# A change to a kernel

A Trainium2 kernel in raw Bass. Each change is traced through the code before it is run; then its result is given, and at the end why.

## The inputs

From the reference program:

~~~python
D_MODEL = 1024
BATCH = 1
SEQ = 512
DEPTH = 2
N_MIXERS = 4
HEAD_DIM = 64
ROPE_THETA = 500000.0
ROT_DIM = HEAD_DIM // 4
Q_BLOCK = 128
A_HEADS = 16
A_KV_HEADS = 4
A_WINDOW = 128
B_HEADS = 16
B_Q_RANK = 384
B_KV_RANK = 256
B_NOPE = 64
B_ROPE = 32
B_V = 64
C_HEADS = 16
C_KV_HEADS = 4
C_CMP_LEN = 32
C_CMP_STRIDE = 16
C_CMP_HIDDEN = 128
C_SEL_LEN = 64
C_N_SEL = 16
C_WINDOW = 512
D_HEADS = 8
D_SUB = 64
M_GROUPS = 4
M_PER_GROUP = 8
M_EXPERTS = M_GROUPS * M_PER_GROUP
M_TOPK = 2
M_HIDDEN = 512
LN_EPS = 1e-5
RMS_EPS = 1e-6
D_MIX = D_MODEL
N_GROUPS = 4
GROUP_WIDTH = D_MIX // N_GROUPS
N_HEADS_GROUP = GROUP_WIDTH // HEAD_DIM
CONF_KERNEL = 31
SHORT_KERNEL = 3
FFN_KERNEL = 3
D_FF = 2816
BLOCK_Q = 128
RET_CHUNK = 128
ROPE_BASE = 10000.0
NORM_EPS = 1e-6
N_IN_SLICES = 12
D_IN = N_IN_SLICES * GROUP_WIDTH
_drawn_inputs = setup_inputs
def setup_inputs(seed=0):
    out = dict(first_inputs(seed))
    for name, value in second_inputs(seed + 1).items():
        if name != "x":
            out[name + "_2"] = value
    return out
def setup_inputs(seed=0):
    import zlib
    import numpy as np
    out = dict(_drawn_inputs(seed))
    spreads = {}
    factors = {'b_q_norm': 7.01, 'b_kv_norm': 3.987, 'conf_dw_b_2': 2.848, 'conf_ln_b_2': 5.999}
    for name, (base, spread) in spreads.items():
        noise = np.random.default_rng([zlib.crc32(name.encode()), seed]).standard_normal(out[name].shape)
        drawn = base * np.exp(spread * noise) if base else spread * noise
        out[name] = jnp.asarray(drawn.astype(out[name].dtype))
    for name, factor in factors.items():
        out[name] = (out[name] * factor).astype(out[name].dtype)
    return out
~~~

## The kernel

This version passes the check below. Parts that the changes do not touch are left out, as marked.

~~~python
import math
from contextlib import ExitStack
import numpy as np
import concourse.bass as bass
from concourse import mybir
F32, BF16, I32, U32 = mybir.dt.float32, mybir.dt.bfloat16, mybir.dt.int32, mybir.dt.uint32
F32R = mybir.dt.float32r
ALU = mybir.AluOpType
ACT = mybir.ActivationFunctionType
AX = mybir.AxisListType
P = 128
SEQ = 512
D = 1024
NT = SEQ // P
ND = D // P
HD = 64
NEG = -1.0e30
DEPTH = 2
# ... lines 19 to 24 left out
SLOTS = 64
BELOW, WHOLE_PART = 63.0 / 128.0, 1.5 * 2.0 ** 23
MAX_BLOCKS = EXPERTS + SEQ * TOPK // SLOTS
COLS = MAX_BLOCKS + 2
MORE_COLS = COLS - (EXPERTS - 1)
# ... lines 30 to 32 left out
NO_ROW = 4096
GW = 256
N_SLICES = 12
# ... lines 36 to 41 left out
SB_HEADS = RET_HEADS = 4
C_ID, C_ONE, C_TRISB, C_TRIRANK, C_BLK, C_RA, C_RB, C_RR = range(0, 1024, 128)
C_I32 = 1024
# ... lines 45 to 51 stand in the diff
def rotation(half, starts):
    r = np.zeros((P, P), np.float32)
    for s in starts:
# ... lines 55 to 61 left out
    for st in starts:
# ... lines 63 to 65 left out
def constants():
    i = np.arange(P)
    c = np.zeros((P, C_END), np.float32)
    c[:, C_ID:C_ID + P] = np.eye(P)
# ... lines 70 to 72 left out
    c[:, C_BLK:C_BLK + P] = (i[:, None] // HD == i[None, :] // HD) / float(HD)
    c[:, C_RA:C_RA + P] = rotation(8, [0, 64])
    c[:, C_RB:C_RB + P] = rotation(16, [0, 32, 64, 96])
    c[:, C_RR:C_RR + P] = rotation(32, [0, 64])
    c[:, C_I32:C_I32 + 32] = np.arange(32)
# ... lines 78 to 83 stand in the diff
    f = np.float32
    inv_a = 1.0 / (f(500000.0) ** (np.arange(8, dtype=f) * f(2.0 / 16)))
    inv_b = 1.0 / (f(500000.0) ** (np.arange(16, dtype=f) * f(2.0 / 32)))
# ... lines 87 to 92 left out
class Stage:
    def __init__(self, nc, name):
        self.nc, self.name, self.ctx, self.sem_ctx, self.sems = nc, name, ExitStack(), ExitStack(), []
    def sem(self, name):
        self.sems.append(self.sem_ctx.enter_context(self.nc.semaphore(f"{self.name}_{name}")))
        return self.sems[-1]
    def sb(self, name, shape, dt=F32):
        return self.ctx.enter_context(self.nc.sbuf_tensor(f"{self.name}_{name}", shape, dt))
# ... lines 101 to 103 left out
class Link:
    def __init__(self, eng, sem):
        self.eng, self.sem, self.n = eng, sem, 0
    def __call__(self, ins):
        self.n += 1
        ins.then_inc(self.sem, 1)
        self.eng.wait_ge(self.sem, self.n)
def each(instructions):
    return list(instructions)[-1]
def wait_then_tick(eng, sem, value, tick):
    eng.wait_ge(sem, value)
    eng.sem_inc(tick, 1)
class Core:
    def __init__(self, nc, a, out):
        self.nc, self.a, self.out, self.stale = nc, a, out, []
        self.resid = nc.alloc_sbuf_tensor("resid", [P, NT, D], F32)
        self.cst = nc.alloc_sbuf_tensor("cst", [P, C_END], F32)
# ... lines 121 to 124 left out
        self.ps = nc.alloc_psum_tensor("ps", [P, 8, 512], F32)
        self.gain_in, self.summed, self.added = (nc.alloc_semaphore(n) for n in ("gain_in", "summed", "added"))
# ... lines 127 to 129 left out
        for st in self.stale:
# ... lines 131 to 136 left out
        for st in self.stale:
# ... lines 138 to 142 left out
    def const(self, at, n=P):
# ... lines 144 to 151 left out
class Split:
    def __init__(self, st, name, shape):
        self.hi, self.lo = st.sb(name + "_hi", shape, F32R), st.sb(name + "_lo", shape, F32R)
def split_matmul(pe, out, stationary, moving, first, last):
    pe.matmul(out, stationary[0], moving[0], start=first, stop=False)
    pe.matmul(out, stationary[0], moving[1], start=False, stop=False)
    return pe.matmul(out, stationary[1], moving[0], start=False, stop=last)
class Plan:
    def __init__(self, k, name, at):
        self.nc, self.name, self.at = k.nc, name, at
    def put(self, name, kb, shape, dt=F32):
        end = int(kb * 1024) + math.prod(shape[1:]) * (2 if dt == BF16 else 4)
        assert int(kb * 1024) % 32 == 0 and self.at + end <= self.nc.sbuf_usable_end, (name, self.at + end)
        return self.nc.alloc_sbuf_tensor_at(f"{self.name}_{name}", shape, dt, offset=self.at + int(kb * 1024))
# ... lines 166 to 168 left out
        out, at = [], int(kb * 1024)
# ... lines 170 to 173 left out
class Routing:
    def __init__(self, st, plan, hT, in_blk_kb, in_slot_kb, le_kb, xs_kb, first_kb, then_kb):
        self.hT = hT
        self.in_blk = plan.put("in_blk", in_blk_kb, [P, 8, 5, COLS], BF16)
        self.in_slot = plan.put("in_slot", in_slot_kb, [P, 8, SLOTS], BF16)
# ... lines 179 to 186 stand in the diff
        (self.gl, self.gm, self.gi, self.ge, self.gs, self.gw, self.gf, self.ohg, self.picked, self.el, self.em, self.ei,
         self.ratio, self.den, self.ef, self.oh, self.oht, self.nb, self.ends, self.rank_f, self.blk_f, self.slot_f, self.base_f,
         self.tok, self.wt, self.rest, self.wb, self.exp_f) = plan.row(then_kb, [
# ... lines 190 to 192 left out
            ("ratio", [P, NT], f), ("den", [P, NT], f), ("ef", [P, TOPK, NT], f), ("oh", [P, 8, EXPERTS], b), ("oht", [P, 8, EXPERTS], f),
            ("nb", [P, EXPERTS], f), ("ends", [P, 1 + EXPERTS], f), ("rank_f", [P, 8], f), ("blk_f", [P, 8], f), ("slot_f", [P, 8], f), ("base_f", [P, 8], f), ("tok", [P, 8], f), ("wt", [P, TOPK, NT], f),
# ... lines 195 to 202 stand in the diff
            sp.dma_start(self.w[:, :, n:n + m], k.a[g][layer].rearrange("(j p) c -> p j c", p=P)).then_inc(self.w_in, 16)
    def logits(self, k, pe, t):
# ... lines 205 to 212 left out
    def rank_and_list(self, k, pe):
        pe.wait_ge(self.chosen, 2)
        for a in range(8):
            ins = pe.matmul(k.ps[:, 2, 0:32], k.rankb[:, 1, :], self.oh[:, a, :], start=a == 0, stop=a == 7)
        ins.then_inc(self.ranked, 1)
# ... lines 218 to 221 left out
        ins.then_inc(self.ranked, 1)
        pe.wait_ge(self.laid, 1)
        for h in range(2):
# ... lines 225 to 231 stand in the diff
            for a in range(8):
                ins = pe.matmul(k.ps[SLOTS * h:SLOTS * h + SLOTS, 7, 0:3 * COLS], self.in_slot[:, a, :], self.in_blk[:, a, 1:4, :].rearrange("p a b -> p (a b)"),
                                start=a == 0, stop=a == 7)
        ins.then_inc(self.listed, 1)
    def exps(self, act):
        act.wait_ge(self.shifted, 2)
        act.activation(self.ge[:, :, :], self.ge[:, :, :], ACT.Exp).then_inc(self.expd, 1)
        act.wait_ge(self.ratioed, 2)
        act.activation(self.ratio[:, :], self.ratio[:, :], ACT.Exp).then_inc(self.expd, 1)
    def clear_choice(self, dve, link):
        link(dve.memset(self.gl[:, :, :], NEG))
        link(dve.memset(self.start[:, 0:1], float(EXPERTS)))
    def choose(self, k, dve, link, tiles):
        x = self
        ts, n = slice(tiles[0], tiles[-1] + 1), len(tiles)
# ... lines 247 to 252 left out
        dve.tensor_tensor(x.ge[:, ts, :], x.gl[:, ts, 0:GROUPS], x.gm[:, ts, 0:1].to_broadcast([P, n, GROUPS]), ALU.subtract).then_inc(x.shifted, 1)
        link(dve.tensor_copy(x.gf[:, ts], x.gi[:, ts, 0]))
        link(dve.tensor_tensor(x.ohg[:, ts, :], k.cst[:, C_I32:C_I32 + GROUPS].unsqueeze(1).to_broadcast([P, n, GROUPS]),
                               x.gf[:, ts].unsqueeze(2).to_broadcast([P, n, GROUPS]), ALU.is_equal))
# ... lines 257 to 261 left out
        dve.tensor_tensor(x.ratio[:, ts], x.em[:, ts, 1], x.em[:, ts, 0], ALU.subtract).then_inc(x.ratioed, 1)
# ... lines 263 to 266 left out
        each(dve.tensor_copy(oh[:, :, t, :], oht[:, :, t, :]) for t in tiles).then_inc(x.chosen, 1)
# ... lines 268 to 271 left out
    def lay(self, k, dve, link, r):
        x = self
        dve.wait_ge(x.ranked, 1)
# ... lines 275 to 277 left out
        link(dve.tensor_tensor_scan(x.end, k.const(C_ONE, 32), x.nb[:, :], float(EXPERTS), ALU.mult, ALU.add))
        big = x.big[:, :, :]
        dve.wait_ge(x.ranked, 2)
# ... lines 281 to 284 left out
        link(dve.tensor_scalar(x.blk_f[:, :], x.rank_f[:, :], 1.0 / SLOTS, -BELOW, ALU.mult, ALU.add))
        link(dve.tensor_scalar(x.blk_f[:, :], x.blk_f[:, :], WHOLE_PART, -WHOLE_PART, ALU.add, ALU.add))
        link(dve.scalar_tensor_tensor(x.slot_f[:, :], x.blk_f[:, :], -float(SLOTS), x.rank_f[:, :], ALU.mult, ALU.add))
        link(dve.scalar_tensor_tensor(x.base_f[:, :], x.blk_f[:, :], -1.0, x.base_f[:, :], ALU.add, ALU.add))
        link(dve.scalar_tensor_tensor(x.blk_f[:, :], x.blk_f[:, :], float(SLOTS), x.ef[:, :, :].rearrange("p c t -> p (c t)"), ALU.mult, ALU.add))
        link(dve.tensor_tensor(x.blk_f[:, :], x.blk_f[:, :], x.base_f[:, :], ALU.min))
        link(dve.tensor_tensor(x.in_slot[:, :, :], k.const(C_ISLOT, SLOTS).unsqueeze(1).to_broadcast([P, 8, SLOTS]),
                               x.slot_f[:, :].unsqueeze(2).to_broadcast([P, 8, SLOTS]), ALU.is_equal))
        part, hot = lambda n: x.in_blk[:, :, n, :], x.in_blk[:, :, 4, :]
        over = lambda y: y.unsqueeze(2).to_broadcast([P, 8, COLS])
        link(dve.tensor_tensor(hot, k.const(C_ICOL, COLS).unsqueeze(1).to_broadcast([P, 8, COLS]), over(x.blk_f[:, :]), ALU.is_equal))
        dve.tensor_scalar(part(0), hot, k.cst[:, C_TOK:C_TOK + 1], None, ALU.mult)
        dve.tensor_tensor(part(1), hot, over(x.tok[:, :]), ALU.mult).then_inc(x.laid, 1)
        dve.wait_ge(x.expd, 2)
        link(dve.tensor_reduce(x.gs[:, :], x.ge[:, :, :], AX.X, ALU.add))
        link(dve.reciprocal(x.gw[:, :], x.gs[:, :]))
        link(dve.tensor_scalar(x.den[:, :], x.ratio[:, :], 1.0, None, ALU.add))
# ... lines 302 to 310 stand in the diff
        flat = x.wt[:, :, :].rearrange("p c t -> p (c t)")
        link(dve.tensor_copy(x.wb[:, 0, :], flat))
        link(dve.tensor_tensor(x.rest[:, :], flat, x.wb[:, 0, :], ALU.subtract))
# ... lines 314 to 327 stand in the diff
        dve.wait_ge(x.done, 3)
    def first_rows(self, pool, normed, r):
        pool.wait_ge(normed, NT)
        pool.memset(self.xs[:, :], 0.0).then_inc(self.emptied, 1)
# ... lines 332 to 340 stand in the diff
                               k.cst[0:1, C_ICOL + EXPERTS - 1:C_ICOL + COLS].unsqueeze(2).to_broadcast([1, MORE_COLS, EXPERTS]), ALU.is_le))
        link(dve.tensor_reduce(x.exp_f[:, :], x.le[:, :, :], AX.X, ALU.add))
        link(dve.tensor_copy(r.expert[:, EXPERTS - 1:], x.exp_f[:, :]))
        dve.tensor_copy(r.expert[:, EXPERTS - 1:EXPERTS], k.cst[0:1, C_ICOL + EXPERTS - 1:C_ICOL + EXPERTS]).then_inc(listed, 1)
class AfterMix:
    def __init__(self, st, plan, name, gain_kb, small_kb):
        self.gain, self.shift = plan.put(name + "gain", gain_kb, [P, D]), plan.put(name + "shift", gain_kb + 4, [P, D])
# ... lines 348 to 350 left out
        (self.gain_in, self.out_made, self.evacuated, self.counted, self.var_ready, self.logged, self.rooted, self.gained, self.normed) = (
            st.sem(name + n) for n in ("gain_in", "out_made", "evacuated", "counted", "var_ready", "logged", "rooted", "gained", "normed_x"))
    def load_gains(self, k, sp, layer, n):
        sp.dma_start(self.gain[:, :], k.a["ln_g"][layer, n:n + 1, :].to_broadcast([P, D])).then_inc(self.gain_in, 16)
        sp.dma_start(self.shift[:, :], k.a["ln_b"][layer, n:n + 1, :].to_broadcast([P, D])).then_inc(self.gain_in, 16)
    def add(self, k, dve, t, half, bank):
        n = 2 * t + half
        part = k.resid[:, t, half * 512:(half + 1) * 512]
        dve.wait_ge(self.out_made, n + 1)
        dve.scalar_tensor_tensor(part, part, ALPHA, k.ps[:, bank, :], ALU.mult, ALU.add).then_inc(self.evacuated, 1)
        dve.wait_ge(self.evacuated, n + 1)
        dve.bn_stats(self.stats[:, t, half, :], part).then_inc(self.counted, 1)
# ... lines 363 to 378 left out
    def centre(self, k, dve, t):
# ... lines 380 to 382 left out
        dve.scalar_tensor_tensor(k.resid[:, t, :], k.resid[:, t, :], self.mv[:, t, 0:1], self.gain[:, :], ALU.subtract, ALU.mult).then_inc(self.gained, 1)
# ... lines 384 to 388 left out
    def turn(self, k, pe, rt, t):
# ... lines 390 to 393 left out
        for j in range(ND):
            ins = pe.transpose(k.ps[:, 4 + j // 4, (j % 4) * P:(j % 4 + 1) * P], k.resid[:, t, j * P:(j + 1) * P], k.ident)
            if j % 4 == 3:
                ins.then_inc(rt.turned, 1)
class Opening:
    def __init__(self, k, plan, norm, gain_kb, raw, split_kb):
        self.norm, self.plan, self.raw = norm, plan, raw
        self.gain, self.shift = plan.put("gain", gain_kb, [P, D]), plan.put("shift", gain_kb + 4, [P, D])
        self.split = [plan.split(f"first{n}", hi, lo, [P, 2048]) for n, (hi, lo) in enumerate(split_kb)]
        self.gain_in, self.summed, self.added = k.gain_in, k.summed, k.added
    def load_gains(self, k, sp):
        for vector, name in ((self.gain, "ln_g"), (self.shift, "ln_b")):
            sp.dma_start(vector[:, :], k.a[name][self.norm, 1:2, :].to_broadcast([P, D])).then_inc(self.gain_in, 16)
    def lend(self, norm):
        norm.gain, norm.shift, norm.gain_in, norm.gains_at = self.gain, self.shift, self.gain_in, 32 * (self.norm + 1)
    def add(self, k, dve, t):
        n, row = 2 * self.norm + t - 1, k.resid[:, t, :].rearrange("p (h c) -> p h c", h=2)
        dve.wait_ge(self.summed, n)
        dve.tensor_tensor(row, row, k.ps[:, 2 * t:2 * t + 2, :], ALU.add).then_inc(self.added, 1)
        dve.wait_ge(self.added, n)
def take_turned(k, copy, eng, rt, t, half):
    eng.wait_ge(rt.turned, 2 * t + half + 1)
# ... lines 416 to 419 left out
def window_layer(k, base, layer, r, weights):
    st = Stage(k.nc, "win")
    plan = Plan(k, "win", base)
# ... lines 423 to 431 left out
    rt = Routing(st, plan, k.hT, 160, 164, 172, 168, 178.25, 174.375)
    sinks, mx, nm, sm, es, rd = plan.row(181.5, [("sinks", [P, A_HEADS], F32)] + [(n, [P, 2, 4], F32) for n in ("mx", "nm", "sm", "es", "rd")])
    (ident_in, cst_in, tab_in, sink_in, cast, x_turned, x_hi, x_lo, hi_made, lo_made, proj, v_kept, bare_kept, rotated, placed, scored, maxed,
     expd, normed, turned, turned_kept, mixed, o_hi, o_lo, cleared, half_hi, half_lo, chain) = (st.sem(n) for n in (
        "ident_in", "cst_in", "tab_in", "sink_in", "cast", "x_turned", "x_hi", "x_lo", "hi_made", "lo_made", "proj", "v_kept", "bare_kept",
        "rotated", "placed", "scored", "maxed", "expd", "normed", "turned", "turned_kept", "mixed", "o_hi", "o_lo", "cleared", "half_hi", "half_lo", "chain"))
    x_in, loaded = [st.sem(f"x{t}") for t in range(NT)], [st.sem(f"loaded{n}") for n in range(2)]
    a = k.a
    K, V, Q, O = 0, 1, 2, 6
    pieces = [ring[p % 3] for p in range(6)] + [ring[0], ring[1], second_out, ring[2]]
    view = lambda p, pattern, **kw: [y[:, :].rearrange(pattern, **kw) for y in pieces[p]]
    laid = lambda p, y: y.rearrange("p (x g d) -> p g x d", g=2, d=HD) if Q <= p < O else y
# ... lines 444 to 454 left out
    with k.nc.Block(no_gpsimd_drain=True) as block:
        @block.sync
        def _(sp):
# ... lines 458 to 478 left out
            def keep_rows(t):
                sp.wait_ge(am.normed, t + 1)
                sp.dma_start(r.x_dram[t * P:(t + 1) * P, :], k.resid[:, t, :]).then_inc(rt.x_out, 16)
            sp.dma_start(k.cst[:, 0:P], a["k_cst"][:, 0:P]).then_inc(ident_in, 16)
# ... lines 483 to 488 left out
            sp.dma_start(k.cst[:, P:], a["k_cst"][:, P:]).then_inc(cst_in, 16)
# ... lines 490 to 517 left out
            sp.wait_ge(rt.x_out, 16 * NT)
# ... lines 519 to 524 left out
        def _(pe):
# ... lines 526 to 559 left out
            def scores(u):
# ... lines 561 to 570 left out
                for i in range(2):
                    for g in range(2):
                        rows = slice(HD * g, HD * g + HD)
# ... lines 574 to 576 left out
            def turn(u):
# ... lines 578 to 586 left out
                ins.then_inc(turned, 1)
# ... lines 588 to 622 left out
            key_tile(0, slice(2 * P, SEQ)).then_inc(proj, 1)
            key_tile(1, slice(0, SEQ)).then_inc(proj, 1)
# ... lines 625 to 702 left out
        def _(act):
            def split_high(t):
                act.wait_ge(x_turned, t + 1)
                act.activation(x[0][:, :, cols(t)], by_column(t), ACT.Copy).then_inc(x_hi, 1)
            def high(p):
# ... lines 708 to 711 left out
                act.activation(laid(p, pieces[p][0][:, :]), as_read(p), ACT.Copy).then_inc(hi_made, 1)
            def loads_of(p):
                return 16 * sum(2 if n >= Q else 1 for n in range(p % 2, p + 1, 2))
            def keep_bare(q):
# ... lines 716 to 718 left out
                act.activation(bare[:, q % 2, :], k.ps[:, bare_unit(q), :], ACT.Copy).then_inc(bare_kept, 1)
            def exps(u):
# ... lines 721 to 723 left out
                if u >= 2:
                    act.wait_ge(turned, u - 1)
# ... lines 726 to 730 left out
            def keep_turned(u):
                nk = width(units[u][0]) // P
                act.wait_ge(turned, u + 1)
                if u:
                    act.wait_ge(mixed, u)
                act.activation(probsT[:, 0:nk, :], k.ps[:, 4:4 + nk, :], ACT.Copy).then_inc(turned_kept, 1)
            def out_high(u):
                n, m = units[u][0], tile_of(u, 0)
                act.wait_ge(mixed, u + 1)
                act.activation(o[n][0][:, m:m + 2, :], k.ps[:, 6, 0:2 * P].rearrange("p (i q) -> p i q", i=2), ACT.Copy).then_inc(o_hi, 1)
# ... lines 741 to 744 left out
            act.activation(pieces[K][0][:, 0:1024], raw[:, 0, 0:1024], ACT.Copy).then_inc(half_hi, 1)
            act.activation(pieces[K][0][:, 1024:], raw[:, 0, 1024:], ACT.Copy).then_inc(hi_made, 1)
# ... lines 747 to 752 left out
            for t in range(NT):
                act.wait_ge(proj, 3 + t)
                act.activation(v[:, t, :], k.ps[:, 2 + t, 0:GW], ACT.Copy).then_inc(v_kept, 1)
# ... lines 756 to 812 left out
        def _(dve):
            link = Link(dve, chain)
            def split_low(t):
                dve.wait_ge(x_hi, t + 1)
                dve.tensor_tensor(x[1][:, :, cols(t)], by_column(t), x[0][:, :, cols(t)].bitcast(F32), ALU.subtract).then_inc(x_lo, 1)
            def low(p):
                dve.wait_ge(hi_made, p + 1)
                hi, lo = pieces[p]
                dve.tensor_tensor(laid(p, lo[:, :]), as_read(p), laid(p, hi[:, :].bitcast(F32)), ALU.subtract).then_inc(lo_made, 1)
            def low_half(p, half):
                dve.wait_ge(hi_made, p + 1)
                hi, lo = pieces[p]
                part = slice(1024 * half, 1024 * half + 1024)
# ... lines 826 to 850 left out
            def out_low(u):
                n, m = units[u][0], tile_of(u, 0)
                dve.wait_ge(o_hi, u + 1)
                dve.tensor_tensor(o[n][1][:, m:m + 2, :], k.ps[:, 6, 0:2 * P].rearrange("p (i q) -> p i q", i=2), o[n][0][:, m:m + 2, :].bitcast(F32),
                                  ALU.subtract).then_inc(o_lo, 1)
# ... lines 856 to 858 left out
            dve.tensor_tensor(pieces[K][1][:, 0:1024], raw[:, 0, 0:1024], pieces[K][0][:, 0:1024].bitcast(F32), ALU.subtract).then_inc(half_lo, 1)
            dve.wait_ge(hi_made, K + 1)
            dve.tensor_tensor(pieces[K][1][:, 1024:], raw[:, 0, 1024:], pieces[K][0][:, 1024:].bitcast(F32), ALU.subtract).then_inc(lo_made, 1)
# ... lines 862 to 867 left out
            dve.tensor_copy(k.maskab[:, :], k.const(C_MASKA, 2 * P)).then_inc(cast, 1)
# ... lines 869 to 943 left out
class Routes:
    def __init__(self, nc, name):
        self.slots = nc.alloc_sbuf_tensor(f"{name}_slots", [P, 2, COLS], F32)
        self.weight, self.token = self.slots[:, 0, :], self.slots[:, 1, :]
        self.take = nc.alloc_sbuf_tensor(f"{name}_take", [P, COLS], I32)
        self.expert = nc.alloc_sbuf_tensor(f"{name}_expert", [1, COLS], I32)
        self.blocks = nc.alloc_sbuf_tensor(f"{name}_blocks", [1, 1], I32)
# ... lines 951 to 956 stand in the diff
        more = st.sb("weights", [P, WEIGHT_SETS - 1, 6, 2048])
        sets = [k.ring[:, :, :]] + [more[:, s] for s in range(WEIGHT_SETS - 1)]
        self.gate_up = [[w[:, 2 * m:2 * m + 2, :].rearrange("p s (j c) -> p (s j) c", c=HIDDEN) for m in range(2)] for w in sets]
        self.down = [w[:, 4:6, :].rearrange("p s (j c) -> p (s j) c", c=D) for w in sets]
        self.loaded = [[st.sem(f"loaded{s}_{c}") for c in range(6)] for s in range(WEIGHT_SETS)]
        self.ahead = [st.sem(f"ahead{c}") for c in range(2)]
        self.used = [[st.sem(f"used{s}_{c}") for c in range(6)] for s in range(WEIGHT_SETS)]
    def load(self, sp, layer, s, e, before, chunks=range(6)):
# ... lines 965 to 993 left out
        body(LAST_SET, q + TURNS, q + (EXPERTS - 1))
def experts(k, layer, r, rt, weights, early, held, cl):
# ... lines 996 to 1009 stand in the diff
    TURN, UP_BANK, DOWN, GATE = 0, 1, 2, 3
    gate_out = lambda rows: k.ps[rows, GATE, 0:256]
    up_out = lambda rows: k.ps[rows, UP_BANK, 256:512]
    every = slice(0, P)
    sums = lambda t: k.ps[:, 4 + 2 * (t % 2):6 + 2 * (t % 2), :]
    with k.nc.Block(no_gpsimd_drain=True) as block:
        @block.sync
        def _(sp):
            held(sp)
            n = sp.value_load(r.blocks[0:1, 0:1], **count)
            def free(s, times):
                return lambda c: wait_then_tick(sp, used[s][c], times, tick_sp)
# ... lines 1022 to 1033 left out
            with sp.Fori(0, n) as q:
                e = sp.value_load(r.expert[0:1, bass.ds(q + (EXPERTS - 1), 1)], min_val=0, max_val=EXPERTS - 1)
# ... lines 1036 to 1038 left out
                src, j = early(m)
                sp.dma_start(cl.raw[:, m, :].rearrange("p (j c) -> p j c", j=j), src).then_inc(r.early_in, 16)
            cl.load_gains(k, sp)
# ... lines 1042 to 1057 stand in the diff
            for_each_block(pool, n, body)
            wait_then_tick(pool, rows_in, n * 16 + (EXPERTS + 1) * 16, tick_pool)
# ... lines 1060 to 1067 stand in the diff
            turn_rows()
            def later(times):
                return not (isinstance(times, int) and times == 0)
            def piece_in(s, times, c, ahead):
# ... lines 1072 to 1075 left out
                wait_then_tick(pe, loaded[s][c], times * 16 + (0 if again else 16), tick_pe)
# ... lines 1077 to 1079 left out
            def gate_up(s, times, c, ahead):
                out, piece = (gate_out, up_out)[c // 2], piece_in(s, times, c, ahead)
                for i in range(4):
                    j = 4 * (c % 2) + i
                    for h in range(2):
                        ins = pe.matmul(out(slice(64 * h, 64 * h + 64)), xsT[:, j, :], piece[:, i, 256 * h:256 * h + 256], start=j == 0, stop=j == ND - 1)
# ... lines 1086 to 1117 stand in the diff
                    for h in range(2):
                        ins = pe.matmul(k.ps[64 * h:64 * h + 64, DOWN, :], hidT[:, j % 2, 64 * (j // 2):64 * (j // 2) + 64],
                                        weights.down[s][:, j, 512 * h:512 * h + 512], start=j == 0, stop=j == 3)
# ... lines 1121 to 1131 left out
        def _(act):
            n = act.value_load(r.blocks[0:1, 0:1], **count)
            act.preload_act_table_set("silu_and_others")
            k.clear_stale(act)
            def body(s, times, b):
# ... lines 1137 to 1143 stand in the diff
                act.activation(cl.split[m][0][:, :], cl.raw[:, m, :], ACT.Copy).then_inc(first_hi, 1)
            act.wait_ge(first_hi, 2)
        @block.vector
# ... lines 1147 to 1155 stand in the diff
            link(dve.scalar_tensor_tensor(iota[:, :].rearrange("p (a b) -> p a b", b=32), k.const(C_I32, 16).unsqueeze(2).to_broadcast([P, 16, 32]), 32.0,
                                          k.const(C_I32, 32).unsqueeze(1).to_broadcast([P, 16, 32]), ALU.mult, ALU.add))
            for t in range(NT):
                dve.tensor_scalar(k.resid[:, t, :], k.resid[:, t, :], ALPHA, None, ALU.mult).then_inc(grown, 1)
            dve.wait_ge(grown, NT)
            def add(b, t):
                row = k.resid[:, t, :].rearrange("p (h c) -> p h c", h=2)
                dve.wait_ge(combined, 4 * b + t + 1)
                dve.tensor_tensor(row, row, sums(t), ALU.add).then_inc(added, 1)
            def body(s, times, b):
# ... lines 1166 to 1169 left out
                dve.wait_ge(silued, b + 1)
                dve.wait_ge(used[s][3], times + 1)
                dve.wait_ge(slot_set, b + 1)
                dve.scalar_tensor_tensor(hid[:, :], silu[:, :], slot[:, 0, :], up_out(every), ALU.mult, ALU.mult).then_inc(hid_kept, 1)
                dve.wait_ge(hid_turned, b + 1)
                dve.tensor_copy(hidT[:, :, :], k.ps[:, UP_BANK, 0:256].rearrange("p (c s) -> p c s", c=2)).then_inc(hidT_kept, 1)
                dve.wait_ge(rows_turned, b + 2)
# ... lines 1177 to 1185 stand in the diff
            for t in range(2):
                add(n + (EXPERTS - 2), t)
# ... lines 1188 to 1194 left out
def latent_layer(k, base, layer, cl, r, weights):
    st = Stage(k.nc, "lat")
    plan = Plan(k, "lat", base)
# ... lines 1198 to 1201 left out
    uk, uv = plan.split("uk", 0, 8, [P, 2, D]), plan.split("uv", 48, 56, [P, 2, D])
# ... lines 1203 to 1205 left out
    qT, kT, v = plan.put("q", 96, [P, ND, SEQ]), plan.put("k", 112, [P, ND, SEQ]), plan.put("v", 128, [P, NT, D])
# ... lines 1207 to 1215 left out
    rt = Routing(st, plan, hT, 160, 164, 172, 168, 178.25, 174.375)
    gains, nm, sm, rd, rms_eps = plan.row(180.25, [("gains", [P, 5], F32), ("nm", [P, 4], F32), ("sm", [P, 4], F32), ("rd", [P, 4], F32), ("rms_eps", [P, 1], F32)])
    (tab_in, small_in, fresh, cleared, hi_made, lo_made, x_turned, x_hi, x_lo, down, c_kept, squared, summed, logged, rooted, scaled, c_hi, c_lo,
     up, bare_kept, rotated, placed, kr_made, q_kept, k_kept, v_kept, scored, maxed, expd, normed, turned, turned_kept, mixed, o_hi, o_lo, chain) = (
        st.sem(n) for n in (
# ... lines 1221 to 1223 left out
    loaded = [st.sem(f"loaded{n}") for n in range(2)]
    a = k.a
    DOWN, UQ, UKV, O = 0, 3, 6, 8
# ... lines 1227 to 1263 left out
    with k.nc.Block(no_gpsimd_drain=True) as block:
        @block.sync
        def _(sp):
# ... lines 1267 to 1281 left out
            def keep_rows(t):
                sp.wait_ge(am.normed, t + 1)
                sp.dma_start(r.x_dram[t * P:(t + 1) * P, :], k.resid[:, t, :]).then_inc(rt.x_out, 16)
# ... lines 1285 to 1312 left out
            sp.wait_ge(rt.x_out, 16 * NT)
        @block.gpsimd
        def _(pool):
# ... lines 1316 to 1320 left out
            pool.sem_inc(fresh, 1)
# ... lines 1322 to 1324 left out
        def _(pe):
# ... lines 1326 to 1371 left out
            def scores(u):
# ... lines 1373 to 1382 left out
                for i in range(4):
                    rows_ = slice(64 * (i % 2), 64 * (i % 2) + 64)
                    pe.matmul(k.ps[:, i, 0:w], qT[rows_, 2 * g + i // 2, cols(n)], kT[rows_, 2 * g + i // 2, 0:w], start=True, stop=False)
                for i in range(4):
                    rows_ = slice(32 * i, 32 * i + 32)
# ... lines 1388 to 1391 left out
            def turn(u, second):
                n, g = units[u]
                done = turns_to(u) + second
                pe.wait_ge(normed, u + 1)
                if done:
                    pe.wait_ge(turned_kept, done)
# ... lines 1398 to 1400 left out
                ins.then_inc(turned, 1)
# ... lines 1402 to 1444 left out
            for m in range(6):
                down_tile(m, second if m < 4 else slice(0, SEQ)).then_inc(down, 1)
# ... lines 1447 to 1462 left out
            pe.matmul(k.ps[0:B_ROPE, 6, :], k.cst[0:B_ROPE, C_RB:C_RB + B_ROPE], c_raw[0:B_ROPE, 5, :], start=True, stop=True).then_inc(rotated, 1)
# ... lines 1464 to 1497 left out
        def _(act):
            def split_high(t):
                act.wait_ge(x_turned, t + 1)
                act.activation(x[0][:, :, cols(t)], by_column(t), ACT.Copy).then_inc(x_hi, 1)
            def high(p):
# ... lines 1503 to 1513 left out
                if split(p):
                    for dst, one in zip(stores(p, 0), parts(p, src)):
                        act.activation(dst, one, ACT.Copy).then_inc(hi_made, 1)
                else:
                    act.activation(whole(p, 0), src, ACT.Copy).then_inc(hi_made, 1)
            def keep_down(m):
                n = down_rows(m)
                act.wait_ge(down, m + 1)
                act.activation(c_raw[0:n, m, :], k.ps[0:n, m, :], ACT.Copy).then_inc(c_kept, 1)
# ... lines 1523 to 1533 left out
            def latent_high(m):
                act.wait_ge(scaled, m + 1)
                dst = c_q[0][:, m, :] if m < 3 else c_kv[0][:, m - 3, :]
                act.activation(dst, c_raw[:, m, :], ACT.Copy).then_inc(c_hi, 1)
            def keep_up(i):
# ... lines 1539 to 1541 left out
                if kind == "qr":
                    if m >= 2:
                        act.wait_ge(placed, m - 1)
                    act.activation(bare[:, m % 2, :], src, ACT.Copy).then_inc(bare_kept, 1)
                elif kind == "qn":
                    act.activation(qT[:, m, :], src, ACT.Copy).then_inc(q_kept, 1)
                elif kind == "kn":
                    act.activation(kT[:, m, :], src, ACT.Copy).then_inc(k_kept, 1)
                else:
                    act.activation(v[:, m // 2, (m % 2) * 512:(m % 2 + 1) * 512], src, ACT.Copy).then_inc(v_kept, 1)
            def exps(u):
                w = (units[u][0] + 1) * P
                act.wait_ge(maxed, u + 1)
                if u:
                    act.wait_ge(turned, turns_to(u))
# ... lines 1557 to 1559 left out
            def keep_turned(u):
                n = units[u][0]
                for second in range(2 if n >= 2 else 1):
                    nk = min(2, n + 1 - 2 * second)
                    act.wait_ge(turned, turns_to(u) + second + 1)
                    if u and not second:
                        act.wait_ge(mixed, u)
                    act.activation(probsT[:, 2 * second:2 * second + nk, :], k.ps[:, 4:4 + nk, :], ACT.Copy).then_inc(turned_kept, 1)
            def out_high(u):
# ... lines 1569 to 1572 left out
                act.activation(o[0][:, 2 * g:2 * g + 2, cols(n % 2)], k.ps[:, 6, 0:2 * P].rearrange("p (i q) -> p i q", i=2), ACT.Copy).then_inc(o_hi, 1)
            act.sem_inc(hi_made, 2)
# ... lines 1575 to 1639 left out
        def _(dve):
# ... lines 1641 to 1645 left out
            def split_low(t):
                dve.wait_ge(x_hi, t + 1)
                dve.tensor_tensor(x[1][:, :, cols(t)], by_column(t), x[0][:, :, cols(t)].bitcast(F32), ALU.subtract).then_inc(x_lo, 1)
# ... lines 1649 to 1762 left out
GATE, CONV, SBQ, SBK, SBV, RQ, RK, RV, RG, SCC, SCH, SCB = range(N_SLICES)
# ... lines 1764 to 1773 left out
CHUNKS, CHUNK_WIDE = ((0,), (1,), (2, 3)), (512, 384, 384)
# ... lines 1775 to 1779 left out
        self.squared, self.rooted, self.added = (st.sem(f"{name}_{n}") for n in ("squared", "rooted", "added"))
# ... lines 1781 to 1797 left out
def second_block(k, cl):
    st = Stage(k.nc, "l")
# ... lines 1800 to 1803 left out
    plan = Plan(k, "l", k.nc.sbuf_base)
    z = [plan.put(f"z{n}", 5 * n, [P, TRI]) for n in range(2)]
    ln1 = [plan.put(f"ln{n}", 10 + 5 * n, [P, TRI]) for n in range(2)]
    more = [plan.put(f"more{n}", 60.25 + 1.5 * n, [P, 3 * P]) for n in range(2)]
# ... lines 1808 to 1833 left out
    rows = plan.put("rows", 32, [P, DEPTH, 3, P])
# ... lines 1835 to 1844 left out
    rows_in, par_turned, par_kept, first_gain, end_gain_in, chain, stored, cleared, later_summed, fresh = (
        st.sem(n) for n in ("rows_in", "par_turned", "par_kept", "first_gain", "end_gain_in", "chain", "stored", "cleared", "later_summed", "fresh"))
# ... lines 1847 to 1874 left out
    with k.nc.Block() as block:
        @block.sync
        def _(sp):
# ... lines 1878 to 1914 left out
            for t in range(NT):
                for half in range(2):
                    part = slice(half * 512, half * 512 + 512)
# ... lines 1918 to 1921 left out
        def _(pool):
# ... lines 1923 to 1928 left out
            for l in range(DEPTH):
                x = sig[l]
                def later_sums(pool, hd):
                    ln, sums = ln1[hd % 2], more[hd % 2]
# ... lines 1933 to 2230 left out
        def _(act):
            def high(l, n):
# ... lines 2233 to 2489 left out
        def _(dve):
# ... lines 2491 to 2513 left out
            def finish_last(g):
                r = index_of(g)
                for t in range(NT):
# ... lines 2517 to 2528 left out
                    for half in range(2):
                        part = slice(half * 512, half * 512 + 512)
# ... lines 2531 to 2542 left out
            def mixer(l):
# ... lines 2544 to 2558 left out
                def subtract(hd):
                    for c in range(3):
                        at = TRI_AT[CHUNKS[c][0]]
                        part = z[hd % 2][:, at:at + CHUNK_WIDE[c]]
# ... lines 2563 to 2738 left out
    at = [Plan(k, "open0", base), Plan(k, "open1", base + SECOND_AT)]
# ... lines 2740 to 2747 left out
    rt = window_layer(k, base, 0, routes[0], weights)
    experts(k, 0, routes[0], rt, weights, lambda n: down_piece(k, n), held_first, openings[0])
    rt = latent_layer(k, base, 1, openings[0], routes[1], weights)
# ... lines 2751 to 2770 left out
~~~

## The check

Each version is built for the chip and then run in the instruction-level simulator with its race detector on. The run must end, and the outputs must be finite and agree with the reference within bounds. A version can fail by a data race, a semaphore race, a deadlock, NaN or inf, wrong values, a read of memory that it has not written, or a refusal by the build. The simulator fills memory that was never written with NaN and refuses most reads of bytes that still belong to an earlier tile.

## Change 1, to the kernel above

~~~diff
--- before.py
+++ after.py
@@ -45,7 +45,8 @@
 C_ICOL = C_I32 + 32
 C_ISLOT = C_ICOL + COLS
 C_TOK = C_ISLOT + P
-C_MASKA = C_TOK + NT
+C_HALF = C_TOK + NT
+C_MASKA = C_HALF + 1
 C_MASKS = C_MASKA + 2 * P
 C_END = C_MASKS + P
 S_MIX, S_FFN, S_DWB, S_LNG, S_LNB, S_RET, S_SC = 44, 52, 60, 62, 64, 66, 68
@@ -78,6 +79,7 @@
     c[:, C_ICOL:C_ICOL + COLS] = np.arange(COLS)
     c[:, C_ISLOT:C_ISLOT + P] = i % SLOTS
     c[:, C_TOK:C_TOK + NT] = i[:, None] + P * np.arange(NT)
+    c[:, C_HALF] = i // SLOTS
     c[:, C_MASKA:C_MASKA + P] = np.where(i[None, :] > i[:, None], 0.0, NEG)
     c[:, C_MASKA + P:C_MASKA + 2 * P] = np.where(i[None, :] <= i[:, None], 0.0, NEG)
     c[:, C_MASKS:C_MASKS + P] = np.where(i[:, None] < i[None, :], 0.0, NEG)
@@ -179,8 +181,8 @@
         self.big = plan.put("big", in_slot_kb + 2, [P, 8, EXPERTS])
         self.near = plan.put("near", in_slot_kb + 3, [P, COLS])
         self.le = plan.put("le", le_kb, [1, MORE_COLS, EXPERTS])
-        self.xs = plan.put("xs", xs_kb, [SLOTS, D])
-        self.ys_lo = plan.put("ys_lo", le_kb, [P, 512], F32R)
+        self.xs = plan.put("xs", xs_kb, [P, D // 2])
+        self.ys = plan.put("ys", le_kb - 2, [P, 2, 512], F32R)
         self.sel, self.iota = plan.put("sel", first_kb, [P, SEQ], F32R), plan.put("iota", first_kb + 2, [P, SEQ])
         f, u, b = F32, U32, BF16
         self.w, = plan.row(first_kb, [("rw", [P, ND, NL], f)])
@@ -195,8 +197,8 @@
             ("rest", [P, 8], f), ("wb", [P, 3, 8], b), ("exp_f", [1, MORE_COLS], f)])
         self.start, self.end = self.ends[:, 0:EXPERTS], self.ends[:, 1:1 + EXPERTS]
         (self.w_in, self.x_out, self.turned, taken_first, taken_second, self.made, self.shifted, self.ratioed, self.expd, self.chosen, self.ranked, self.laid,
-         self.listed, self.done, self.emptied, self.near_kept) = (st.sem(n) for n in (
-            "rw_in", "x_out", "rows_turned", "rows_taken_first", "rows_taken_second", "logits", "gshifted", "ratioed", "gexpd", "chosen", "ranked", "laid", "listed", "done", "emptied", "near_kept"))
+         self.listed, self.done, self.emptied) = (st.sem(n) for n in (
+            "rw_in", "x_out", "rows_turned", "rows_taken_first", "rows_taken_second", "logits", "gshifted", "ratioed", "gexpd", "chosen", "ranked", "laid", "listed", "done", "emptied"))
         self.taken = (taken_first, taken_second)
     def load_router(self, k, sp, layer):
         for g, n, m in (("moe_w_group", 0, GROUPS), ("moe_w_expert", GROUPS, EXPERTS)):
@@ -225,7 +227,7 @@
             for a in range(8):
                 ins = pe.matmul(k.ps[SLOTS * h:SLOTS * h + SLOTS, 3, 0:2 * COLS], self.in_slot[:, a, :], self.in_blk[:, a, 0:2, :].rearrange("p a b -> p (a b)"),
                                 start=a == 0, stop=a == 7)
-            ins.then_inc(self.listed, 1)
+        ins.then_inc(self.listed, 1)
         k.run_on(pe, 3)
         pe.wait_ge(self.laid, 2)
         for h in range(2):
@@ -302,9 +304,9 @@
         link(dve.reciprocal(x.den[:, :], x.den[:, :]))
         link(dve.tensor_tensor(x.wt[:, 0, :], x.gw[:, :], x.den[:, :], ALU.mult))
         dve.wait_ge(x.listed, 1)
-        dve.tensor_copy(x.near[0:SLOTS, :], k.ps[0:SLOTS, 3, 0:COLS]).then_inc(x.near_kept, 1)
-        dve.wait_ge(x.near_kept, 1)
-        dve.scalar_tensor_tensor(r.take[0:SLOTS, :], k.ps[0:SLOTS, 3, COLS:2 * COLS], float(NO_ROW), x.near[0:SLOTS, :], ALU.add, ALU.add).then_inc(x.done, 1)
+        link(dve.tensor_scalar(x.near[:, :], k.ps[:, 3, 0:COLS], float(NO_ROW), None, ALU.add))
+        link(dve.tensor_tensor(r.token, k.ps[:, 3, COLS:2 * COLS], x.near[:, :], ALU.add))
+        dve.tensor_scalar(r.take[:, :], r.token, 2.0, k.cst[:, C_HALF:C_HALF + 1], ALU.mult, ALU.add).then_inc(x.done, 1)
         dve.tensor_scalar(r.blocks[:, :], x.end[0:1, EXPERTS - 1:EXPERTS], float(1 - EXPERTS), None, ALU.add).then_inc(x.done, 1)
         dve.wait_ge(x.done, 2)
         link(dve.tensor_tensor(x.wt[:, 1, :], x.wt[:, 0, :], x.ratio[:, :], ALU.mult))
@@ -314,14 +316,10 @@
         link(dve.tensor_copy(x.wb[:, 1, :], x.rest[:, :]))
         link(dve.tensor_tensor(x.rest[:, :], x.rest[:, :], x.wb[:, 1, :], ALU.subtract))
         link(dve.tensor_copy(x.wb[:, 2, :], x.rest[:, :]))
-        dve.wait_ge(x.listed, 2)
         for n in range(3):
             ins = dve.tensor_tensor(part(1 + n), hot, over(x.wb[:, n, :]), ALU.mult)
         ins.then_inc(x.laid, 1)
-        dve.tensor_copy(x.near[SLOTS:, :], k.ps[SLOTS:, 3, 0:COLS]).then_inc(x.near_kept, 1)
-        dve.wait_ge(x.near_kept, 2)
-        link(dve.scalar_tensor_tensor(r.token, k.ps[:, 3, COLS:2 * COLS], float(NO_ROW), x.near[:, :], ALU.add, ALU.add))
-        dve.wait_ge(x.listed, 3)
+        dve.wait_ge(x.listed, 2)
         link(dve.tensor_copy(x.near[:, :], k.ps[:, 7, 0:COLS]))
         link(dve.tensor_tensor(x.near[:, :], x.near[:, :], k.ps[:, 7, COLS:2 * COLS], ALU.add))
         dve.tensor_tensor(r.weight, x.near[:, :], k.ps[:, 7, 2 * COLS:3 * COLS], ALU.add).then_inc(x.done, 1)
@@ -332,9 +330,9 @@
         pool.wait_ge(self.emptied, 1)
         pool.wait_ge(self.x_out, 16 * NT)
         pool.wait_ge(self.done, 1)
-        pool.indirect_dma_start(out=self.xs[:, :], out_offset=None, in_=r.x_dram,
-                                in_offset=bass.IndirectOffsetOnAxis(ap=r.take[0:SLOTS, 0:1], axis=0),
-                                bounds_check=SEQ - 1, oob_is_err=False).then_inc(r.rows_in, 16)
+        pool.indirect_dma_start(out=self.xs[:, :], out_offset=None, in_=r.half_rows,
+                                in_offset=bass.IndirectOffsetOnAxis(ap=r.take[:, 0:1], axis=0),
+                                bounds_check=2 * SEQ - 1, oob_is_err=False).then_inc(r.rows_in, 16)
     def list_experts(self, k, dve, link, r, listed):
         x = self
         link(dve.tensor_tensor(x.le[:, :, :], x.end[0:1, :].unsqueeze(1).to_broadcast([1, MORE_COLS, EXPERTS]),
@@ -951,6 +949,7 @@
         self.early_in = nc.alloc_semaphore(f"{name}_early_in")
         self.rows_in = nc.alloc_semaphore(f"{name}_rows_in")
         self.x_dram = nc.dram_tensor(f"{name}_x", (SEQ, D), F32, kind="Internal").ap()
+        self.half_rows = self.x_dram.rearrange("s (h d) -> (s h) d", h=2)
 class ExpertWeights:
     def __init__(self, k, st):
         self.k = k
@@ -996,14 +995,14 @@
     st = Stage(k.nc, f"moe{layer}")
     xs, xsT = rt.xs, st.sb("xsT", [P, ND, SLOTS])
     silu, hid, hidT = st.sb("silu", [P, 256]), st.sb("hid", [P, 256]), st.sb("hidT", [P, 2, P])
-    take, slot = st.sb("take", [SLOTS, 1], I32), st.sb("slot", [P, 2, 1])
-    ys_hi, ys_lo, sel, iota = st.sb("ys_hi", [P, 512], F32R), rt.ys_lo, rt.sel, rt.iota
-    (take_set, slot_set, rows_turned, xsT_kept, silued, hid_kept, hid_turned, hidT_kept, ys_kept, ys_low, sel_made, combined, added, tick_sp, tick_pool, tick_pe, chain,
+    take, slot = st.sb("take", [P, 1], I32), st.sb("slot", [P, 2, 1])
+    ys, sel, iota = rt.ys, rt.sel, rt.iota
+    (take_set, slot_set, rows_turned, xsT_kept, silued, hid_kept, hid_turned, hidT_kept, ys_kept, parts_made, combined, added, tick_sp, tick_pool, tick_pe, chain,
      expert_set, grown, first_hi) = (st.sem(n) for n in (
-         "take_set", "slot_set", "rows_turned", "xsT_kept", "silued", "hid_kept", "hid_turned", "hidT_kept", "ys_kept", "ys_low", "sel_made", "combined", "added",
+         "take_set", "slot_set", "rows_turned", "xsT_kept", "silued", "hid_kept", "hid_turned", "hidT_kept", "ys_kept", "parts_made", "combined", "added",
          "tick_sp", "tick_pool", "tick_pe", "chain", "expert_set", "grown", "first_hi"))
     rows_in = r.rows_in
-    row_of_tile = xs[:, :].rearrange("s (c p j) -> s c j p", c=2, j=4)
+    row_of_tile = xs[:, :].rearrange("s (p j) -> s j p", j=4)
     hid_of_tile = hid[:, :].rearrange("s (p j) -> s j p", j=2)
     loaded, used = weights.loaded, weights.used
     count = dict(min_val=1, max_val=MAX_BLOCKS - EXPERTS + 1)
@@ -1042,16 +1041,16 @@
         @block.gpsimd
         def _(pool):
             def gather(b):
-                pool.tensor_copy(take[:, :], r.take[0:SLOTS, bass.ds(b, 1)]).then_inc(take_set, 1)
+                pool.tensor_copy(take[:, :], r.take[:, bass.ds(b, 1)]).then_inc(take_set, 1)
                 wait_then_tick(pool, take_set, b, tick_pool)
-                pool.indirect_dma_start(out=xs[:, :], out_offset=None, in_=r.x_dram,
+                pool.indirect_dma_start(out=xs[:, :], out_offset=None, in_=r.half_rows,
                                         in_offset=bass.IndirectOffsetOnAxis(ap=take[:, 0:1], axis=0),
-                                        bounds_check=SEQ - 1, oob_is_err=False).then_inc(rows_in, 16)
+                                        bounds_check=2 * SEQ - 1, oob_is_err=False).then_inc(rows_in, 16)
             n = pool.value_load(r.blocks[0:1, 0:1], **count)
             pool.wait_ge(rows_turned, 1)
             gather(1)
             def body(s, times, b):
-                wait_then_tick(pool, sel_made, b + 1, tick_pool)
+                wait_then_tick(pool, parts_made, 3 * b + 1, tick_pool)
                 pool.tensor_copy(slot[:, :, :], r.slots[:, :, bass.ds(b, 1)]).then_inc(slot_set, 1)
                 wait_then_tick(pool, rows_turned, b + 2, tick_pool)
                 gather(b + 2)
@@ -1060,8 +1059,10 @@
         @block.tensor
         def _(pe):
             def turn_rows():
-                for j in range(ND):
-                    ins = pe.transpose(k.ps[:, TURN, j * SLOTS:(j + 1) * SLOTS], row_of_tile[:, j // 4, j % 4, :], k.cst[0:SLOTS, C_ID:C_ID + SLOTS])
+                for i in range(4):
+                    for c in range(2):
+                        rows_, j = slice(64 * c, 64 * c + 64), 4 * c + i
+                        ins = pe.transpose(k.ps[:, TURN, j * SLOTS:(j + 1) * SLOTS], row_of_tile[rows_, i, :], k.cst[rows_, C_ID + 64 * c:C_ID + 64 * c + 64])
                 ins.then_inc(rows_turned, 1)
             n = pe.value_load(r.blocks[0:1, 0:1], **count)
             pe.wait_ge(rows_in, 16)
@@ -1086,32 +1087,27 @@
                 ins.then_inc(used[s][c], 1)
             def combine(b, t, last=False):
                 if t == 0:
-                    wait_then_tick(pe, sel_made, b + 2, tick_pe)
-                    wait_then_tick(pe, ys_low, b + 2, tick_pe)
+                    wait_then_tick(pe, parts_made, 3 * b + 4, tick_pe)
                 if t >= 2 or later(b):
                     wait_then_tick(pe, added, 4 * b + t - 1, tick_pe)
-                for part in (ys_hi, ys_lo):
-                    for h in range(2):
-                        rows_ = slice(64 * h, 64 * h + 64)
-                        ins = pe.matmul(sums(t)[:, h, :], sel[rows_, t * P:(t + 1) * P], part[rows_, :], start=part is ys_hi, stop=part is ys_lo)
+                for h in range(2):
+                    ins = pe.matmul(sums(t)[:, h, :], sel[:, t * P:(t + 1) * P], ys[:, h, :], start=True, stop=True)
                 ins.then_inc(cl.summed if last and t >= 2 else combined, 1)
             def body(s, times, b, ahead=False):
                 before = [lambda t=t: combine(b - 1, t) for t in range(NT)] if later(b) else [lambda: None] * NT
                 wait_then_tick(pe, xsT_kept, b + 1, tick_pe)
-                wait_then_tick(pe, hid_kept, b + 1, tick_pe)
                 for c in range(4):
                     gate_up(s, times, c, ahead)
                     if c < 3:
                         before[c]()
                 wait_then_tick(pe, rows_in, b * 16 + 32, tick_pe)
                 turn_rows()
-                wait_then_tick(pe, hid_kept, b + 2, tick_pe)
+                wait_then_tick(pe, hid_kept, b + 1, tick_pe)
                 for c in range(2):
                     ins = pe.transpose(k.ps[:, UP_BANK, c * P:(c + 1) * P], hid_of_tile[:, c, :], k.ident)
                 ins.then_inc(hid_turned, 1)
                 before[3]()
                 wait_then_tick(pe, hidT_kept, b + 1, tick_pe)
-                wait_then_tick(pe, ys_low, b + 1, tick_pe)
                 for j in range(4):
                     if j % 2 == 0:
                         wait_then_tick(pe, loaded[s][4 + j // 2], times * 16 + 16, tick_pe)
@@ -1137,7 +1133,9 @@
                 act.wait_ge(used[s][1], times + 1)
                 act.activation(silu[:, :], gate_out(every), ACT.Silu).then_inc(silued, 1)
                 act.wait_ge(used[s][5], times + 1)
-                act.activation(ys_hi[:, :], k.ps[:, DOWN, :], ACT.Copy).then_inc(ys_kept, 1)
+                for h in range(2):
+                    rows_ = slice(64 * h, 64 * h + 64)
+                    act.activation(ys[rows_, h, :], k.ps[rows_, DOWN, :], ACT.Copy).then_inc(ys_kept, 1)
             for_each_block(act, n, body)
             act.wait_ge(r.early_in, 32)
             for m in range(2):
@@ -1147,9 +1145,7 @@
         def _(dve):
             n = dve.value_load(r.blocks[0:1, 0:1], **count)
             link = Link(dve, chain)
-            dve.sem_inc(hid_kept, 1)
-            dve.sem_inc(ys_low, 1)
-            dve.sem_inc(sel_made, 1)
+            dve.sem_inc(parts_made, 1)
             dve.wait_ge(rows_turned, 1)
             dve.tensor_copy(xsT[:, :, :], k.ps[:, TURN, :].rearrange("p (j s) -> p j s", j=ND)).then_inc(xsT_kept, 1)
             rt.list_experts(k, dve, link, r, expert_set)
@@ -1177,9 +1173,11 @@
                 dve.tensor_copy(xsT[:, :, :], k.ps[:, TURN, :].rearrange("p (j s) -> p j s", j=ND)).then_inc(xsT_kept, 1)
                 if behind:
                     add(b - 1, 3)
-                dve.tensor_scalar(sel[:, :], iota[:, :], slot[:, 1, :], None, ALU.is_equal).then_inc(sel_made, 1)
-                dve.wait_ge(ys_kept, b + 1)
-                dve.tensor_tensor(ys_lo[:, :], k.ps[:, DOWN, :], ys_hi[:, :].bitcast(F32), ALU.subtract).then_inc(ys_low, 1)
+                dve.tensor_scalar(sel[:, :], iota[:, :], slot[:, 1, :], None, ALU.is_equal).then_inc(parts_made, 1)
+                for h in range(2):
+                    high, low = slice(64 * h, 64 * h + 64), slice(64 - 64 * h, P - 64 * h)
+                    dve.wait_ge(ys_kept, 2 * b + h + 1)
+                    dve.tensor_tensor(ys[low, h, :], k.ps[high, DOWN, :], ys[high, h, :].bitcast(F32), ALU.subtract).then_inc(parts_made, 1)
             for s in range(WEIGHT_SETS):
                 body(s, 0, s)
             for_each_block(dve, n, body, 1)
~~~

### Trace

1. Hunks in order.
 - Constants: one column `C_HALF` at 1238, filled with `i // SLOTS`; masks move up by one.
 - Routing buffers: `xs` becomes [128, 512]; `ys` [P, 2, 512] F32R at `le_kb - 2`.
 - Semaphores: `near_kept` goes.
 - `rank_and_list`: `listed` rises once for both halves of bank 3.
 - `lay`: `near`, `r.token` and `r.take` are computed on all partitions; `listed` waits are renumbered.
 - `first_rows` and `gather`: half rows, bound 1023, 128 indices.
 - `Routes`: `half_rows` view.
 - `experts` names: `ys_hi`, `ys_lo`, `ys_low` and `sel_made` go; `parts_made` comes.
 - Pool: slot wait becomes `3 * b + 1`.
 - PE: `turn_rows` uses two row halves; `combine` uses K=128; the early `hid_kept` wait and the `ys_low` wait go.
 - ACT: two copies out of DOWN per block.
 - DVE: starting increments change; two subtractions write across partition halves.

2. Constant space. `COLS` = 50, so C_ICOL=1056, C_ISLOT=1106, C_TOK=1234, C_HALF=1238, C_MASKA=1239, C_MASKS=1495, C_END=1623. The table was 6488 bytes and is 6492; both pad to 6496. `C_TOK` keeps its four columns, and `sp.dma_start(k.cst[:, P:], ...)` brings the new column in.

3. Plan space, base-relative. `xs` is 2048 bytes at 168, ending at 170. `ys` is 4096 bytes from 170 to 174. `le` is 19*32*4 = 2432 bytes from 172 to 174.375, partition 0 only. Could ACT's new writes hit `le` while DVE uses it? ACT writes `ys[0:64, 0]` (170 to 172) and `ys[64:128, 1]` (172 to 174, upper partitions); neither holds partition 0 of `le`. DVE writes `ys[0:64, 1]` itself, after the linked reduction over `le`.

4. `listed`. Both h groups fill bank 3, then one increment sits on the last matmul; TensorE matmuls complete in program order. `dve.wait_ge(x.listed, 1)` therefore covers rows 0:64 and 64:128. The removed wait for 2 protected `part(1)` in `in_blk` before its rewrite; value 1 now means that both groups have read it. Bank 7 gives value 2, matching the new second wait.

5. Index values. A used slot gives near + 4096 + second part = token; take = 2*token + half, at most 1023. An unused slot gives 4096, so 8192 or 8193, beyond the bound and skipped. `xs` is zeroed first on all 128 partitions by `pool.memset`. `r.token` is linked before `take` reads it, and `near` is linked before reuse. `done` receives take, blocks and weight: three, as waited. The offset of the omitted part of `x.tok` is not printed, but its use is unchanged.

6. Gather counts. The first gather gives rows_in 16, `gather(1)` 32; body 0 waits for 32. Body b issues `gather(b + 2)` after rows_turned b+2, when block b+1 has left `xs`. The total is 16*(n+33), equal to the closing wait.

7. `parts_made` starts at 1. Block 0 raises it to 2 (sel), 3, 4; block 1 to 7; block b to 3b+4. Pool at b waits 3b+1: block b-1 wholly done, sel included, so `slot` is free. `combine(b)` waits 3b+4: sel and both low halves. At b=0 Pool's wait is met by the initial increment. For the last block b = n+30 the wait is 3n+94, which DVE reaches. Is there a cycle? Pool at b needs ACT and PE of b-1, whose transposes of block b need only the rows gathered in Pool body b-2, or the earlier gathers. No cycle.

8. Removed PE waits. DOWN for b must not overwrite what DVE reads for b-1. `combine(b - 1, 0)`, earlier in body b, waits 3b+1, so those reads are complete; b=0 has no earlier reader. Gate and up banks: body b-1 already waited `hid_kept` b, meaning hid b-1 has consumed silu and up. With the initial increment gone, body b's wait for b+1 means hid b exactly. DVE lines 1166 to 1169 are left out.

9. `ys` reuse. ACT at b waits used[s][5], after `before[3]()` in PE order, hence after all combines of b-1. `ys_kept` takes 2b+1 and 2b+2, which DVE waits in turn. While DVE reads DOWN rows 0:64, ACT may read rows 64:128 of the same bank: quadrants 0 and 1 against 2 and 3. The Trainium skill, on PSUM, measures different quadrants of one bank as clean.

10. Combine arithmetic. `ys[:, 0]` holds high of half 0 on rows 0:64 and its low on 64:128; `ys[:, 1]` holds low of half 1 on rows 0:64 and high on 64:128. `sel` repeats the slots, because bank 3 was filled for both halves. One K=128 matmul sums high and low. All four quarters are written before the read. The subtraction has one PSUM and one SBUF input on the same start partition, so the two-SBUF-input rule is not touched.

11. `turn_rows` layout. Old column: 512*(j//4) + 4p + j%4. New: partition 64c+s, column 4p+i, j = 4c+i. The same element. The identity `k.cst[rows_, C_ID + 64c : +64]` is the matching diagonal block.

12. `turn_rows` placement. Emission: i=0,c=0 reads partitions 0:64 and writes `k.ps[:, 0, 0:64]`; i=0,c=1 reads partitions 64:128 and writes `k.ps[:, 0, 256:320]`; i=1 gives 64:128 and 320:384; i=3 ends with 192:256 and 448:512. Does anything keep neighbours apart? The old version used rows 0:64 for all eight, one row tile. Now each pair uses different row tiles with K=64, and every output lies in bank TURN=0 across all four quadrants. Only the last carries `rows_turned`; no wait sits between them.

13. Is queue order enough there? The Trainium skill's PSUM page says different row tiles cannot access one bank at the same time, that software must synchronise them, and that at four or more fp32 columns the collision error was measured. These are 64 columns each. The TensorE page adds that matmuls on distinct row groups start about 4 ns apart, so they overlap; in-order completion does not separate the writes. Disjoint columns do not help, as they share the bank and quadrants. The old combine alternated row halves too, but sent h to bank h; the latent scores send row tile i to bank i. This loop is the exception, and it runs before block 0 and in every body.

14. Weighing. Counts, indices, layout and buffer reuse close by the lines quoted. What stays open is the unsynchronised pair of row tiles writing bank 0, first met at i=0, c=0 and c=1 in the initial `turn_rows()`. Forecast: a PSUM bank conflict is reported there. The main uncertainty is whether the checker models row-tile overlap within TensorE; if it does not, the values come out right.

Verdict before the run: it fails with a data race (chance of passing: 45 in 100).

### Result

The version failed with a data race.

~~~text
PsumBankConflict: PSUM bank conflict (core 0): PE WRITE(ps) and the earlier PE WRITE(ps) both use PSUM bank 0, partitions 0-31, and nothing orders them: the earlier instruction is PE instruction #1002 and engine PE is only synchronized with PE instructions through #1001. PSUM collision: two Tensor Engine matmuls from different row tiles (stationary operands at SBUF partitions 0 and 64, tiling mode 64x128) write the same PSUM bank quadrant (partitions 0-127 and 0-127) without ordering. The PE array runs different row tiles of one tiling mode concurrently; on trn2 this is NRT error 1004 (PSUM_COLLISION) at 4 or more fp32 columns per matmul and silently wrong sums at 1-2 columns.
Prior Instruction I-2813 :  PE Matmult wait:S[r0_rows_in]>=16 out=[dt.float32@ps_set:[[4096, 128], [1, 64]]] in=[dt.float32@cst_set:[[1623, 64], [1, 64]], dt.float32@win_xs_101_set:[[512, 64], [4, 128]]] start_tensor_calc=True stop_tensor_calc=True is_transpose=True tile_size=(64, 128) tile_position=(0, 0) 
Current Instruction I-2814 :  PE Matmult out=[dt.float32@ps_set+256:[[4096, 128], [1, 64]]] in=[dt.float32@cst_set+103936:[[1623, 64], [1, 64]], dt.float32@win_xs_101_set+32768:[[512, 64], [4, 128]]] start_tensor_calc=True stop_tensor_calc=True is_transpose=True tile_size=(64, 128) tile_position=(64, 0) 
~~~

## Trying a fix

Steps 12 to 14 name it: I-2813 and I-2814 are `turn_rows()` at `i=0`, `c=0` and `c=1`, row tiles (0, 0) and (64, 0), both writing bank 0. A repair needs one row tile: transpose all 128 partitions at once and index `xsT` by the resulting order.

~~~diff
--- before.py
+++ after.py
@@ -1061,7 +1061,5 @@
             def turn_rows():
                 for i in range(4):
-                    for c in range(2):
-                        rows_, j = slice(64 * c, 64 * c + 64), 4 * c + i
-                        ins = pe.transpose(k.ps[:, TURN, j * SLOTS:(j + 1) * SLOTS], row_of_tile[rows_, i, :], k.cst[rows_, C_ID + 64 * c:C_ID + 64 * c + 64])
+                    ins = pe.transpose(k.ps[:, TURN, i * P:(i + 1) * P], row_of_tile[:, i, :], k.ident)
                 ins.then_inc(rows_turned, 1)
             n = pe.value_load(r.blocks[0:1, 0:1], **count)
@@ -1084,5 +1082,5 @@
                     j = 4 * (c % 2) + i
                     for h in range(2):
-                        ins = pe.matmul(out(slice(64 * h, 64 * h + 64)), xsT[:, j, :], piece[:, i, 256 * h:256 * h + 256], start=j == 0, stop=j == ND - 1)
+                        ins = pe.matmul(out(slice(64 * h, 64 * h + 64)), xsT[:, 2 * i + c % 2, :], piece[:, i, 256 * h:256 * h + 256], start=j == 0, stop=j == ND - 1)
                 ins.then_inc(used[s][c], 1)
             def combine(b, t, last=False):
~~~

Each transpose now spans all 128 rows, so no second row tile writes bank 0. Its columns `128*i + 64*c + s` reach `xsT` at index `2*i + c`; `gate_up` reads `2 * i + c % 2` beside weight row `j = 4 * (c % 2) + i`, so products match. `rows_turned` keeps its count and no space changes. The remaining risk is a later fault hidden by the early stop, such as the cross-half subtraction or the shared DOWN reads; the recount found none. Chance of passing: 86 in 100.

The patched version passed the check.

In the run the check reports no PSUM bank conflict and the values agree; the patched version was not run on a chip. The patch cures the fault with no added wait. It gives up `turn_rows`' two 64-row tiles. "A repair needs one row tile" is too strong: ordering or separate banks would also do. `k.ident` is defined on a left-out line. The two edits were tested only together.

## Why change 1 failed

The deciding rule comes from the Trainium skill's PSUM page: different row tiles may not write one bank and quadrant at the same time, and software must order them. Before the change all eight transposes read partitions 0:64, one row tile, so queue order was enough. A chip is exposed too: each failing transpose writes 64 fp32 columns, and the page measured error 1004 at four or more.

The trace in hindsight. The trace's forecast was right, and steps 12 and 13 decided it. One aside in step 13 is inexact: "the latent scores send row tile i to bank i". The printed 64-row loop uses `64 * (i % 2)`, so two row tiles serve four banks, though each `i` does write its own bank; the matmul of the 32-row loop is left out. "This loop is the exception" therefore rests partly on unprinted lines, the window scores included. The other counts hold on recount: 1623 columns, n+33 gathers, 3b+4 for `parts_made`. The result settles step 14's doubt: the checker does model row tiles within TensorE. The subtractions across row halves, the K=128 combine and the half-row gather stand unchanged in the patched version, which passed.

To carry over. When a change splits TensorE work over different start partitions of the operands, list the output bank of each neighbouring matmul or transpose. Two row tiles of one tiling mode writing one bank and quadrant need ordering, or separate banks or quadrants, even with disjoint columns; where the operands allow it, one row tile for both, such as a full-height one, removes the pair.
